# A change to a kernel

A Trainium2 kernel in Tile for eight cores. Each change is traced through the code before it is run; then its result is given, and at the end why.

## The inputs

From the reference program:

~~~python
D_MODEL = 1024
BATCH = 1
SEQ = 1024
DEPTH = 1
HEAD_DIM = 64
ATTN_HEADS = 8
ATTN_KV_HEADS = 2
ATTN_GROUP = ATTN_HEADS // ATTN_KV_HEADS
WINDOW = 128
ATTN_WIDTH = ATTN_HEADS * HEAD_DIM
ATTN_KV_WIDTH = ATTN_KV_HEADS * HEAD_DIM
RET_HEADS = 4
RET_HEAD_DIM = 128
RET_WIDTH = RET_HEADS * RET_HEAD_DIM
RET_CHUNK = 128
PEER_HEADS = 8
PEER_N_KEYS = 128
PEER_N_EXPERTS = PEER_N_KEYS * PEER_N_KEYS
PEER_QUERY_DIM = 256
PEER_HALF_DIM = PEER_QUERY_DIM // 2
PEER_TOPK = 16
PEER_BLOCK = 128
DEEPNORM_ALPHA = (2 * DEPTH) ** 0.25
DEEPNORM_BETA = (8 * DEPTH) ** -0.25
LN_EPS = 1e-5
GN_EPS = 1e-5
IN_SPLITS = (ATTN_WIDTH, ATTN_KV_WIDTH, ATTN_KV_WIDTH, RET_WIDTH, RET_WIDTH, RET_WIDTH, RET_WIDTH, D_MODEL, D_MODEL)
IN_WIDTH = sum(IN_SPLITS)
V_COLUMN_GROUPS = (2, 5)
kernel_name = "hybrid_swa_retention_peer_deepnorm"
_drawn_inputs = setup_float32
def setup_float32(seed: int = 0) -> dict:
    key = jax.random.key(0)
    ks = jax.random.split(key, 16)
    f32 = jnp.float32
    def normal(k, shape, scale):
        return jax.random.normal(k, shape, f32) * scale
    col_scale = np.concatenate([np.full((w,), DEEPNORM_BETA if i in V_COLUMN_GROUPS else 1.0, np.float32)
                                for i, w in enumerate(IN_SPLITS)])
    return {
        "x": normal(ks[0], (BATCH, SEQ, D_MODEL), 1.0),
        "w_in": normal(ks[1], (DEPTH, D_MODEL, IN_WIDTH), D_MODEL ** -0.5) * jnp.asarray(col_scale),
        "attn_sinks": normal(ks[2], (DEPTH, ATTN_HEADS), 0.5),
        "ret_gn_gain": 1.0 + normal(ks[3], (DEPTH, RET_WIDTH), 0.02),
        "w_attn_branch": normal(ks[4], (DEPTH, ATTN_WIDTH, D_MODEL), DEEPNORM_BETA * ATTN_WIDTH ** -0.5),
        "w_ret_branch": normal(ks[5], (DEPTH, RET_WIDTH, D_MODEL), DEEPNORM_BETA * RET_WIDTH ** -0.5),
        "w_out": normal(ks[6], (DEPTH, D_MODEL, D_MODEL), DEEPNORM_BETA * D_MODEL ** -0.5),
        "ln_mix_gain": 1.0 + normal(ks[7], (DEPTH, D_MODEL), 0.02),
        "ln_mix_bias": normal(ks[8], (DEPTH, D_MODEL), 0.02),
        "w_peer_query": normal(ks[9], (DEPTH, D_MODEL, PEER_HEADS * PEER_QUERY_DIM), D_MODEL ** -0.5),
        "peer_sub_keys": normal(ks[10], (DEPTH, 2, PEER_N_KEYS, PEER_HALF_DIM), PEER_HALF_DIM ** -0.5),
        "peer_down": normal(ks[11], (DEPTH, PEER_N_EXPERTS, D_MODEL), D_MODEL ** -0.5),
        "peer_up": normal(ks[12], (DEPTH, PEER_N_EXPERTS, D_MODEL), DEEPNORM_BETA),
        "ln_ffn_gain": 1.0 + normal(ks[13], (DEPTH, D_MODEL), 0.02),
        "ln_ffn_bias": normal(ks[14], (DEPTH, D_MODEL), 0.02),
    }
def setup_float32(seed=0):
    import zlib
    import numpy as np
    out = dict(_drawn_inputs(seed))
    spreads = {}
    factors = {'attn_sinks': 4.683, 'ret_gn_gain': 5.16, 'ln_ffn_gain': 2.741, 'ln_ffn_bias': 2.873}
    for name, (base, spread) in spreads.items():
        noise = np.random.default_rng([zlib.crc32(name.encode()), seed]).standard_normal(out[name].shape)
        drawn = base * np.exp(spread * noise) if base else spread * noise
        out[name] = __import__('jax').numpy.asarray(drawn.astype(out[name].dtype))
    for name, factor in factors.items():
        out[name] = (out[name] * factor).astype(out[name].dtype)
    return out
def setup_inputs():
    return {k: jnp.asarray(v).astype(jnp.bfloat16) for k, v in setup_float32(0).items()}
~~~

## The kernel

This version passes the check below. Parts that the changes do not touch are left out, as marked.

~~~python
import contextlib
import ml_dtypes
import numpy as np
import concourse.bass as bass
import concourse.tile as tile
from concourse import mybir
AF = mybir.ActivationFunctionType
ALU = mybir.AluOpType
AX = mybir.AxisListType
BF = mybir.dt.bfloat16
FH = mybir.dt.float16
F32 = mybir.dt.float32
U32 = mybir.dt.uint32
GRP = [list(range(8))]
ALPHA = 2.0 ** 0.25
EPS = 1e-5
def input_shard_spec():
    full = ("core_a", "core_b", "hbm")
    return {
        "peer_up": (None, full, None),
    }
def _tables():
# ... lines 23 to 44 left out
    sel = np.zeros((128, 24), np.float16)
# ... lines 46 to 49 left out
def kernel(tc, ins, outs):
# ... lines 51 to 62 left out
    NH = 3
    NC = 8 - NH
# ... lines 65 to 68 left out
    V, S, G, T, D = nc.vector, nc.scalar, nc.gpsimd, nc.tensor, nc.sync
    with tc.sbuf_pool(name="c", bufs=1) as gp, \
         tc.tile_pool(name="dr", bufs=1, space=bass.MemoryType.DRAM) as dp, \
# ... lines 72 to 75 left out
        def ps(dt=F32, shape=(128, 512)):
            return pq.tile(list(shape), dt, name="ps", tag="ps", bufs=8)
        ident = gp.tile([128, 128], BF, name="ident")
        S.dma_start(out=ident[:], in_=t_id[:, :])
        xall = cp.tile([128, 8, 1024], BF, name="xall", tag="w16")
        D.dma_start(out=xall[:, 0, :], in_=x_d[0, 0:128, :])
        winA = cp.tile([128, 8, 288], BF, name="winA")
# ... lines 83 to 85 left out
        xp = cp.tile([128, 1024], BF, name="xp", tag="xp")
        D.dma_start(out=xp[:], in_=x_d[0, bass.ds(prev * 128, 128), :])
        wkv = cp.tile([128, 8, 256], BF, name="wkv")
        D.dma_start(out=wkv[:], in_=win[:, :, 512:768])
        winB = cp.tile([128, 8, 320], BF, name="winB", tag="wB")
        D.dma_start(out=winB[:], in_=win[:, :, bass.ds(pid * 320 + 2304, 320)])
        identh = gp.tile([128, 128], FH, name="identh")
        D.dma_start(out=identh[:], in_=t_idh[:, :])
        tab3 = cp.tile([128, 3, 512], FH, name="tab3")
        D.dma_start(out=tab3[:], in_=t_tab[:, :, :, :].rearrange("p a h t -> p a (h t)"))
        nd = cp.tile([128, 256], BF, name="nd")
        D.dma_start(out=nd[:], in_=t_nd[bass.ds(pid, 1), :, :].rearrange("a p f -> (a p) f"))
        wts = cp.tile([128, 7, 4], FH, name="wts")
        D.dma_start(out=wts[:].rearrange("p m h -> p (m h)"), in_=t_w[bass.ds(pid, 1), :, :].rearrange("a p f -> (a p) f"))
        sink = cp.tile([128, 8], BF, name="sink")
        D.dma_start(out=sink[:], in_=ins["attn_sinks"][0:1, :].to_broadcast([128, 8]))
        gng = cp.tile([128, 512], BF, name="gng")
        D.dma_start(out=gng[:], in_=ins["ret_gn_gain"][0:1, :].to_broadcast([128, 512]))
        xc = cp.tile([128, 1024], BF, name="xc")
        D.dma_start(out=xc[:], in_=x_d[0, bass.ds(pid * 128, 128), :])
        lgr = cp.tile([16, 128], BF, name="lgr")
        D.dma_start(out=lgr[0:8, :], in_=ins["ln_mix_gain"][0].rearrange("(k p) -> k p", p=128))
        D.dma_start(out=lgr[8:16, :], in_=ins["ln_mix_bias"][0].rearrange("(k p) -> k p", p=128))
        sub = cp.tile([128, 2, 128], BF, name="sub")
        D.dma_start(out=sub[:], in_=ins["peer_sub_keys"][0].rearrange("a n d -> n a d"))
        wab = cp.tile([128, 4, 1024], BF, name="wab")
        D.dma_start(out=wab[:], in_=ins["w_attn_branch"][0].rearrange("(k p) n -> p k n", p=128))
        mhalf = gp.tile([128, 8], F32, name="mhalf")
        V.memset(mhalf[:], -0.5)
        hsA = cp.tile([128, 8, 288], FH, name="hsA")
        hsB = cp.tile([128, 8, 320], FH, name="hsB")
        hA = cp.tile([128, 8, 288], FH, name="hA")
        hB = cp.tile([128, 8, 320], FH, name="hB")
        ckv = cp.tile([128, 512], BF, name="ckv")
        ckva = cp.tile([128, 8, 512], BF, name="ckva")
        x1T = gp.tile([128, 8, 128], FH, name="x1T")
        x1A = gp.tile([128, 8, 8, 128], FH, name="x1A")
        with tc.collective(replica_groups=GRP, shared_outs=[hA[:], hB[:], ckva[:], x1A[:]], sems=4) as cc:
            xT = cp.tile([128, 8, 1024], BF, name="xT", tag="xT16")
            def tx(b):
                pt = ps(BF, (128, 8, 128))
                for k in range(8):
                    T.transpose(pt[:, k, :], xall[:, b, k * 128:(k + 1) * 128], ident[:])
                V.tensor_copy(xT[:, :, b * 128:(b + 1) * 128], pt[:])
            def mm_b(b, eng):
                p = ps()
                for k in range(8):
                    T.matmul(p[:, :320], xT[:, k, b * 128:(b + 1) * 128], winB[:, k, :], start=(k == 0), stop=(k == 7))
                eng(hsB[:, b, :], p[:, :320])
# ... lines 135 to 146 left out
            wrb = cp.tile([128, 4, 1024], BF, name="wrb")
# ... lines 148 to 151 left out
            idS = cp.tile([128, 8, 128], BF, name="idS")
            for h in range(8):
                V.tensor_scalar(idS[:, h, :], ident[:], 2.0 ** (-(h + 1)), None, op0=ALU.mult)
            nsk = cp.tile([128, 8], F32, name="nsk")
            V.tensor_scalar(nsk[:], sink[:], -1.0, None, op0=ALU.mult)
            xpT = cp.tile([128, 8, 128], BF, name="xpT")
# ... lines 158 to 162 left out
            kaT = cp.tile([128, 256], FH, name="kaT")
            vp = cp.tile([128, 128], FH, name="vp")
# ... lines 165 to 175 left out
            lgc = cp.tile([128, 16], F32, name="lgc")
            skT = gp.tile([128, 2, 128], BF, name="skT")
# ... lines 178 to 180 left out
            qv = cp.tile([128, 4, 2, 64], FH, name="qv")
            V.tensor_copy(qv[:], fa[:, 0:512].rearrange("p (g m d) -> p m g d", g=2, m=4))
            kdec = cp.tile([128, 512], FH, name="kdec")
# ... lines 184 to 189 left out
            qaT = cp.tile([128, 4, 128], FH, name="qaT")
# ... lines 191 to 198 left out
            wo = cp.tile([128, 8, 1024], BF, name="wo", tag="w16")
# ... lines 200 to 203 left out
            mx = cp.tile([128, 8], F32, name="mx")
            nmx = cp.tile([128, 8], F32, name="nmx")
            pr = cp.tile([128, 8, 256], FH, name="pr")
            sums = cp.tile([128, 8], F32, name="sums")
# ... lines 208 to 222 left out
            for hp in range(4):
# ... lines 224 to 230 left out
                if hp == 0:
                    qrT = cp.tile([128, 4, 128], FH, name="qrT")
                    V.tensor_scalar(qrT[:], pt[:, 0:4, :], 128.0 ** -0.5, None, op0=ALU.mult)
                    krT = cp.tile([128, 4, 128], FH, name="krT")
                    V.tensor_copy(krT[:], pt[:, 4:8, :])
            qrD = cp.tile([128, 4, 128], FH, name="qrD")
# ... lines 237 to 241 left out
            rP = cp.tile([128, 4, 128], FH, name="rP")
# ... lines 243 to 247 left out
            prT = cp.tile([128, 16, 128], FH, name="prT")
# ... lines 249 to 261 left out
            lng = cp.tile([128, 1024], BF, name="lng")
            D.dma_start(out=lng[:], in_=ins["ln_mix_gain"][0:1, :].to_broadcast([128, 1024]))
            lnb = cp.tile([128, 1024], BF, name="lnb")
            D.dma_start(out=lnb[:], in_=ins["ln_mix_bias"][0:1, :].to_broadcast([128, 1024]))
            wq = gp.tile([128, 8, 2048], BF, name="wq", tag="w32")
            for k in range(8):
                D.dma_start(out=wq[:, k, :], in_=ins["w_peer_query"][0, k * 128:(k + 1) * 128, :])
            for hd in range(8):
                kv = hd // 4
                for s in range(2):
                    va = vp[:, kv * 64:(kv + 1) * 64] if s == 0 else fa[:, 640 + kv * 64:640 + (kv + 1) * 64]
                    T.matmul(pav[:, hd * 64:(hd + 1) * 64], prT[:, hd * 2 + s, :], va, start=(s == 0), stop=(s == 1))
            esk = cp.tile([128, 8], F32, name="esk")
            V.tensor_tensor(esk[:], nmx[:], nsk[:], op=ALU.subtract)
            S.activation(esk[:], esk[:], AF.Exp)
            V.tensor_tensor(sums[:], sums[:], esk[:], op=ALU.add)
            rsum = cp.tile([128, 8], F32, name="rsum")
            V.reciprocal(rsum[:], sums[:])
            attn = cp.tile([128, 8, 64], FH, name="attn")
            V.tensor_tensor(attn[:], pav[:].rearrange("p (h d) -> p h d", h=8),
                            rsum[:].unsqueeze(2).to_broadcast([128, 8, 64]), op=ALU.mult)
            pro = ps()
            for h in range(4):
                hs = slice(h * 128, (h + 1) * 128)
                T.matmul(pro[:, hs], rP[:, h, :], vr[:, hs], start=True, stop=False)
                for m in range(7):
                    T.matmul(pro[:, hs], qrD[:, h, :], ckv4[:, m, :, h], start=False, stop=(m == 6))
            aT = cp.tile([128, 8, 128], FH, name="aT")
# ... lines 290 to 294 left out
            st = cp.tile([128, 4, 6], F32, name="st")
            mv = cp.tile([128, 4, 2], F32, name="mv")
# ... lines 297 to 300 left out
            rstd = cp.tile([128, 4], F32, name="rstd")
            V.tensor_scalar(rstd[:], mv[:, :, 1], EPS, None, op0=ALU.add)
            G.tensor_tensor(rstd[:], rstd[:], mhalf[:, 0:4], op=ALU.pow)
            tg = cp.tile([128, 512], FH, name="tg")
            S.activation(tg[:], fb[:, 0:512], AF.Tanh, scale=0.5)
            gsil = cp.tile([128, 512], F32, name="gsil")
            V.scalar_tensor_tensor(gsil[:], tg[:], 1.0, fb[:, 0:512], op0=ALU.add, op1=ALU.mult)
            V.scalar_tensor_tensor(gsil[:], gsil[:], 0.5, gng[:], op0=ALU.mult, op1=ALU.mult)
            tab = cp.tile([128, 2, 1024], F32, name="tab")
# ... lines 310 to 313 left out
            rn = cp.tile([128, 512], F32, name="rn")
            ret = cp.tile([128, 512], FH, name="ret")
# ... lines 316 to 329 left out
            mg = cp.tile([128, 1024], FH, name="mg")
            mgT = cp.tile([128, 8, 128], FH, name="mgT")
            for hf in range(2):
                fs = slice(hf * 512, (hf + 1) * 512)
                V.scalar_tensor_tensor(ta[:, fs], ta[:, fs], 1.0, pa[hf][:], op0=ALU.add, op1=ALU.mult)
            pb = [ps(), ps()]
            for hf in range(2):
                for c in range(4):
                    T.matmul(pb[hf][:], aT[:, 4 + c, :], wrb[:, c, hf * 512:(hf + 1) * 512], start=(c == 0), stop=(c == 3))
            for hf in range(2):
                fs = slice(hf * 512, (hf + 1) * 512)
                V.scalar_tensor_tensor(tb[:, fs], tb[:, fs], 1.0, pb[hf][:], op0=ALU.add, op1=ALU.mult)
                V.tensor_tensor(mg[:, fs], ta[:, fs], tb[:, fs], op=ALU.add)
                p = ps(FH, (128, 8, 128))
                for c in range(4):
                    T.transpose(p[:, c, :], mg[:, (hf * 4 + c) * 128:(hf * 4 + c + 1) * 128], identh[:])
                S.copy(mgT[:, hf * 4:hf * 4 + 4, :], p[:, 0:4, :])
            pz = [ps(), ps()]
            for kh in range(2):
# ... lines 349 to 351 left out
            z1 = cp.tile([128, 1024], F32, name="z1", tag="wB")
            s6 = cp.tile([128, 2, 6], F32, name="s6")
            for hf in range(2):
                fs = slice(hf * 512, (hf + 1) * 512)
                V.scalar_tensor_tensor(z1[:, fs], xc[:, fs], ALPHA, pz[hf][:], op0=ALU.mult, op1=ALU.add)
                V.bn_stats(s6[:, hf, :], z1[:, fs])
            m2 = cp.tile([128, 2], F32, name="m2")
            V.bn_aggr(m2[:], s6[:])
            r1 = cp.tile([128, 1], F32, name="r1")
            V.tensor_scalar(r1[:], m2[:, 1:2], EPS, None, op0=ALU.add)
            G.tensor_tensor(r1[:], r1[:], mhalf[:, 0:1], op=ALU.pow)
            nb = cp.tile([128, 1], F32, name="nb")
            V.scalar_tensor_tensor(nb[:], m2[:, 0:1], -1.0, r1[:], op0=ALU.mult, op1=ALU.mult)
            x1n = cp.tile([128, 1024], FH, name="x1n")
            S.activation(x1n[:, 512:1024], z1[:, 512:1024], AF.Identity, scale=r1[:], bias=nb[:])
            V.tensor_scalar(x1n[:, 0:512], z1[:, 0:512], m2[:, 0:1], r1[:], op0=ALU.subtract, op1=ALU.mult)
            for o in range(2):
# ... lines 369 to 371 left out
                for c in range(4):
                    k = o * 4 + c
                    if c < 3:
                        V.tensor_scalar(x1T[:, k, :], p[:, c, :], lgc[:, k:k + 1], lgc[:, 8 + k:9 + k], op0=ALU.mult, op1=ALU.add)
                    else:
                        S.activation(x1T[:, k, :], p[:, c, :], AF.Identity, scale=lgc[:, k:k + 1], bias=lgc[:, 8 + k:9 + k])
            cc.remote_dma_broadcast_einops(x1A[:], x1T[:], remote_sem=cc.sems[3], repeat="R p k t -> S p R k t")
            cc.wait_inc(cc.sems[3], 16, acquire=[x1A[:]])
        x1h = gp.tile([128, 1024], FH, name="x1h")
        G.tensor_tensor(x1h[:], x1n[:], lng[:], op=ALU.mult)
        G.tensor_tensor(x1h[:], x1h[:], lnb[:], op=ALU.add)
        io = gp.tile([128, 128, 16], FH, name="io")
        blk = gp.tile([128, 128], F32, name="blk")
        gb2 = gp.tile([128, 2, 128], BF, name="gb2")
        sel = gp.tile([128, 24], FH, name="sel")
        x1p = gp.tile([128, 8, 128], FH, name="x1p")
        pk3 = gp.tile([128, 3, 8, 16], FH, name="pk3")
        pT = gp.tile([128, 3, 128], FH, name="pT")
        x1d = dp.tile([128, 1024], FH, name="x1d")
        ed = dp.tile([128, 8, 16], U32, name="ed")
        gd = dp.tile([128, 8, 16], F32, name="gd")
        es1.close()
        p2 = es.enter_context(tc.sbuf_pool(name="p2", bufs=1, reuse_waits="tile"))
        pp = es.enter_context(tc.psum_pool(name="pp", bufs=1))
        def ps1(dt=F32, shape=(128, 512)):
            return pp.tile(list(shape), dt, name="ps1", tag="ps1", bufs=4)
        def ps2(dt=F32, shape=(128, 1024)):
            return pp.tile(list(shape), dt, name="ps2", tag="ps2", bufs=2)
        act = p2.tile([128, 16, NC, 128], FH, name="act")
        uw = p2.tile([128, 16, 1024], BF, name="uw")
        grv = [p2.tile([128, 8, 256], FH, name="grv%d" % c) for c in range(8)]
        yrv = [p2.tile([128, 8, 128], BF, name="yrv%d" % c, tag="yrv", bufs=8) for c in range(8)]
        orv = [t[:, :, 0:128].bitcast(BF) for t in grv]
        es3 = contextlib.ExitStack()
        p3 = es3.enter_context(tc.sbuf_pool(name="p3", bufs=1, reuse_waits="tile"))
        dsrc = ins["peer_down"][0].rearrange("(i j) d -> j i d", j=128)
        dst = []
        def load_down(q):
            t = p3.tile([128, 2, 1024], BF, name="dst%d" % q, tag="dst", bufs=4)
            D.dma_start(out=t[:], in_=dsrc[:, bass.ds(pid * 16 + q * 2, 2), :])
            dst.append(t)
        gate0 = p3.tile([128, 2, 1024], BF, name="gate0", tag="dst", bufs=4)
        V.tensor_copy(gate0[0:1, 0, 0:1], x1T[0:1, 7, 0:1])
        D.dma_start(out=gate0[:], in_=dsrc[:, bass.ds(pid * 16, 2), :])
        dst.append(gate0)
        for q in range(1, 4):
            load_down(q)
        qT = p3.tile([128, 16, 128], FH, name="qT")
        hs_ = p3.tile([128, 16, 128], F32, name="hs_", tag="hs")
        def query(g):
            p = ps1()
            for j in range(4):
                for k in range(8):
                    T.matmul(p[:, j * 128:(j + 1) * 128], wq[:, k, (g * 4 + j) * 128:(g * 4 + j + 1) * 128], x1T[:, k, :],
                             start=(k == 0), stop=(k == 7))
            S.copy(qT[:, g * 4:g * 4 + 4, :], p[:].rearrange("p (a t) -> p a t", a=4))
        def score(g):
            p = ps1()
            for j in range(4):
                T.matmul(p[:, j * 128:(j + 1) * 128], qT[:, g * 4 + j, :], skT[:, j % 2, :], start=True, stop=True)
            S.copy(hs_[:, g * 4:g * 4 + 4, :], p[:].rearrange("p (a t) -> p a t", a=4))
        query(0)
        query(1)
        score(0)
        query(2)
        score(1)
        query(3)
        score(2)
        score(3)
        dwT = gp.tile([128, 16, 8, 128], BF, name="dwT", tag="w32")
        def trans(i):
            p = ps1(BF, (128, 8, 128))
            for k in range(8):
                T.transpose(p[:, k, :], dst[i // 2][:, i % 2, k * 128:(k + 1) * 128], ident[:])
            S.copy(dwT[:, i, :, :], p[:])
            if i % 2 and i // 2 + 4 < 8:
                load_down(i // 2 + 4)
        def down(i):
            p = ps2()
            for hf in range(2):
                for k in range(8):
                    T.matmul(p[:, hf * 512:hf * 512 + 64 * NC], dwT[:, i, k, :], x1A[:, hf * 4:(hf + 1) * 4, k, 0:16 * NC],
                             start=(k == 0), stop=(k == 7))
            for hf in range(2):
                S.activation(act[:, i].rearrange("p c (r t) -> p r c t", r=8)[:, hf * 4:hf * 4 + 4],
                             p[:, hf * 512:hf * 512 + 64 * NC].rearrange("p (r c t) -> p r c t", r=4, c=NC), AF.Gelu)
        hv = p3.tile([128, 16, 16], F32, name="hv")
        hi = p3.tile([128, 16, 16], U32, name="hi")
        for sg in range(16):
            row = hs_[:, sg, :]
            V.max(hv[:, sg, 0:8], row)
            V.max_index(hi[:, sg, 0:8], hv[:, sg, 0:8], row)
            V.match_replace(row, hv[:, sg, 0:8], row, -3e38)
            V.max(hv[:, sg, 8:16], row)
            V.max_index(hi[:, sg, 8:16], hv[:, sg, 8:16], row)
        cand = p3.tile([128, 8, 112], F32, name="cand")
        hv4 = hv[:].rearrange("p (h a) s -> p h a s", a=2)
        V.tensor_tensor(cand[:, :, 0:64].rearrange("p h (a b) -> p h a b", a=4),
                        hv4[:, :, 0, 0:4].unsqueeze(3).to_broadcast([128, 8, 4, 16]),
                        hv4[:, :, 1, :].unsqueeze(2).to_broadcast([128, 8, 4, 16]), op=ALU.add)
        V.tensor_tensor(cand[:, :, 64:112].rearrange("p h (a b) -> p h a b", a=12),
                        hv4[:, :, 0, 4:16].unsqueeze(3).to_broadcast([128, 8, 12, 4]),
                        hv4[:, :, 1, 0:4].unsqueeze(2).to_broadcast([128, 8, 12, 4]), op=ALU.add)
        for i in range(8):
            trans(i)
        D.dma_start(out=x1d[:], in_=x1h[:])
        D.dma_start(out=x1p[:], in_=x1d[:].flatten().rearrange("(c p f) -> p c f", c=8, p=128))
        D.dma_start(out=io[:].rearrange("p a b -> p (a b)"), in_=t_io[0:1, :].to_broadcast([128, 2048]))
        D.dma_start(out=sel[:], in_=t_sel[:, :])
        D.dma_start(out=blk[:], in_=t_blk[:, :])
        for a, nm in ((0, "ln_ffn_gain"), (1, "ln_ffn_bias")):
            D.dma_start(out=gb2[:, a, :], in_=ins[nm][0].rearrange("(q f) -> q f", q=8).unsqueeze(0).to_broadcast([16, 8, 128]))
        usrc = ins["peer_up"][0].rearrange("(i j) d -> j i d", j=128)
        for b4 in range(4):
            D.dma_start(out=uw[:, b4 * 4:(b4 + 1) * 4, :], in_=usrc[:, b4 * 4:(b4 + 1) * 4, :])
        for i in range(6):
            down(i)
            trans(8 + i)
        tv = p3.tile([128, 8, 16], F32, name="tv")
        ti = p3.tile([128, 8, 16], U32, name="ti")
        for h in range(8):
            row = cand[:, h, :]
            V.max(tv[:, h, 0:8], row)
            V.max_index(ti[:, h, 0:8], tv[:, h, 0:8], row)
            V.match_replace(row, tv[:, h, 0:8], row, -3e38)
            V.max(tv[:, h, 8:16], row)
            V.max_index(ti[:, h, 8:16], tv[:, h, 8:16], row)
        gt = p3.tile([128, 8, 16], F32, name="gt")
        V.tensor_tensor(gt[:], tv[:], tv[:, :, 0:1].to_broadcast([128, 8, 16]), op=ALU.subtract)
        S.activation(gt[:], gt[:], AF.Exp)
        hie = p3.tile([128, 16, 16, 16], FH, name="hie", tag="hs")
        S.copy(hie[:].rearrange("p x s k -> p (x s) k"),
               hi[:].rearrange("p x s -> p (x s)").unsqueeze(2).to_broadcast([128, 256, 16]))
        ab = p3.tile([128, 4, 128], U32, name="ab")
        tif = ti[:].rearrange("p h k -> p (h k)")
        V.tensor_scalar(ab[:, 0, :], tif, 4, None, op0=ALU.logical_shift_right)
        V.tensor_scalar(ab[:, 1, :], tif, 15, None, op0=ALU.bitwise_and)
        V.tensor_scalar(ab[:, 2, :], tif, 2, None, op0=ALU.logical_shift_right)
        V.tensor_scalar(ab[:, 3, :], tif, 3, None, op0=ALU.bitwise_and)
        abf = p3.tile([128, 4, 128], F32, name="abf")
        V.tensor_copy(abf[:], ab[:])
        lo = p3.tile([128, 128], F32, name="lo")
        V.tensor_scalar(lo[:], abf[:, 0, :], 3.5, None, op0=ALU.is_gt)
        V.scalar_tensor_tensor(abf[:, 2, :], abf[:, 2, :], -12.0, abf[:, 0, :], op0=ALU.add, op1=ALU.subtract)
        V.tensor_tensor(abf[:, 3, :], abf[:, 3, :], abf[:, 1, :], op=ALU.subtract)
        V.tensor_tensor(abf[:, 2:4, :], abf[:, 2:4, :], lo[:].unsqueeze(1).to_broadcast([128, 2, 128]), op=ALU.mult)
        abh = p3.tile([128, 2, 8, 16], FH, name="abh")
        V.tensor_tensor(abh[:].rearrange("p a h k -> p a (h k)"), abf[:, 0:2, :], abf[:, 2:4, :], op=ALU.add)
        hie4 = hie[:].rearrange("p (h a) s k -> p a h s k", a=2)
        oh = p3.tile([128, 8, 16, 16], FH, name="oh")
        for a in range(2):
            V.tensor_tensor(oh[:], abh[:, a].unsqueeze(2).to_broadcast([128, 8, 16, 16]),
                            io[:, 0:16, :].unsqueeze(1).to_broadcast([128, 8, 16, 16]), op=ALU.is_equal)
            V.tensor_tensor(oh[:], oh[:], hie4[:, a], op=ALU.mult)
            for w in (8, 4, 2):
                V.tensor_tensor(oh[:, :, 0:w, :], oh[:, :, 0:w, :], oh[:, :, w:2 * w, :], op=ALU.add)
            V.tensor_tensor(pk3[:, a], oh[:, :, 0, :], oh[:, :, 1, :], op=ALU.add)
        ef = p3.tile([128, 8, 16], F32, name="ef")
        V.scalar_tensor_tensor(ef[:], pk3[:, 0], 128.0, pk3[:, 1], op0=ALU.mult, op1=ALU.add)
        eu = p3.tile([128, 8, 16], U32, name="eu")
        V.tensor_copy(eu[:], ef[:])
        D.dma_start(out=ed[:], in_=eu[:])
        gs = p3.tile([128, 8], F32, name="gs")
        V.tensor_reduce(gs[:], gt[:], axis=AX.X, op=ALU.add)
        V.reciprocal(gs[:], gs[:])
        V.tensor_tensor(gt[:], gt[:], gs[:].unsqueeze(2).to_broadcast([128, 8, 16]), op=ALU.mult)
        D.dma_start(out=gd[:], in_=gt[:])
        V.tensor_copy(pk3[:, 2], gt[:])
        for i in (6, 7):
            down(i)
            trans(8 + i)
        pt = ps1(FH, (128, 8, 128))
        for a in range(3):
            T.transpose(pt[:, a, :], pk3[:, a].rearrange("p h k -> p (h k)"), identh[:])
        V.tensor_copy(pT[:], pt[:, 0:3, :])
        es3.close()
        p4 = es.enter_context(tc.sbuf_pool(name="p4", bufs=1, reuse_waits="tile"))
        down(8)
        with tc.collective(replica_groups=GRP, shared_outs=[t[:] for t in grv + yrv], sems=24) as cc:
            xr, ei, gc, acc = {}, {}, {}, {}
            for c in range(NC, 8):
                cs = slice(c * 16, (c + 1) * 16)
                ei[c] = p4.tile([128, 16], U32, name="ei%d" % c)
                D.dma_start(out=ei[c][:], in_=ed[cs].rearrange("t h k -> h t k"))
                gc[c] = p4.tile([128, 16], F32, name="gc%d" % c)
                D.dma_start(out=gc[c][:], in_=gd[cs].rearrange("t h k -> h t k"))
                xr[c] = p4.tile([128, 1024], FH, name="xr%d" % c, tag="xr", bufs=2)
                D.dma_start(out=xr[c][:], in_=x1d[cs, :].unsqueeze(0).to_broadcast([8, 16, 1024]))
                acc[c] = p4.tile([128, 16], F32, name="acc%d" % c)
                V.memset(acc[c][:], 0.0)
            gbuf = {}
            def gather(c, k):
                t = p4.tile([128, 1024], BF, name="gb", tag="gb", bufs=5)
                G.indirect_dma_start(out=t[:], out_offset=None, in_=ins["peer_down"][0],
                                     in_offset=bass.IndirectOffsetOnAxis(ap=ei[c][:, k:k + 1], axis=0))
                gbuf[c, k] = t
            def dot(c, k):
                t = gbuf.pop((c, k))
                pd = p4.tile([128, 1024], FH, name="pd", tag="pd", bufs=2)
                V.tensor_tensor(pd[:], t[:], xr[c][:], op=ALU.mult)
                S.activation(pd[:], pd[:], AF.Copy, accum_out=acc[c][:, k:k + 1])
            def weigh(c):
                gl = p4.tile([128, 16], F32, name="gl", tag="gl", bufs=2)
                S.activation(gl[:], acc[c][:], AF.Gelu)
                V.tensor_tensor(gl[:], gl[:], gc[c][:], op=ALU.mult)
                L = p4.tile([128, 8, 16], FH, name="L", tag="L", bufs=2)
                V.tensor_tensor(L[:], gl[:].unsqueeze(1).to_broadcast([128, 8, 16]),
                                sel[:, 0:8].unsqueeze(2).to_broadcast([128, 8, 16]), op=ALU.mult)
                p = ps1()
                T.matmul(p[:, 0:16], L[:].rearrange("p h k -> p (h k)"), sel[:, 8:24], start=True, stop=True)
                V.tensor_copy(pT[:, 2, c * 16:(c + 1) * 16], p[:, 0:16])
            AB = {}
            def onehot(c):
                A = p4.tile([128, 128, 16], FH, name="A", tag="A", bufs=2)
                B = p4.tile([128, 128, 16], FH, name="B", tag="B", bufs=1)
                ts_ = slice(c * 16, (c + 1) * 16)
                bc = lambda a: pT[:, a, ts_].unsqueeze(1).to_broadcast([128, 128, 16])
                V.tensor_tensor(A[:], io[:], bc(0), op=ALU.is_equal)
                V.tensor_tensor(A[:], A[:], bc(2), op=ALU.mult)
                V.tensor_tensor(B[:], io[:], bc(1), op=ALU.is_equal)
                AB[c] = (A, B)
            def gates(c):
                A, B = AB.pop(c)
                gs_ = p4.tile([128, 8, 16, 16], FH, name="gs_", tag="gs_", bufs=2)
                gv = gs_[:].rearrange("p r i t -> p (r i) t")
                for t4 in range(4):
                    p = ps1()
                    for j in range(4):
                        t = t4 * 4 + j
                        T.matmul(p[:, j * 128:(j + 1) * 128], B[:, :, t], A[:, :, t], start=True, stop=True)
                    S.copy(gv[:, :, t4 * 4:(t4 + 1) * 4], p[:].rearrange("p (t i) -> p i t", t=4))
                cc.remote_dma_broadcast_einops(grv[c][:], gs_[:].rearrange("p r i t -> p r (i t)"),
                                               remote_sem=cc.sems[c], rearrange="R p S x -> S p R x")
                cc.wait_inc(cc.sems[c], 16, acquire=[grv[c][:]])
            def mult(c):
                a = act[:, :, c % NC, :].rearrange("p i (r t) -> p i r t", r=8)
                g = grv[c][:].rearrange("p r (i t) -> p i r t", i=16)
                if c < NC:
                    V.tensor_tensor(a, a, g, op=ALU.mult)
                else:
                    V.tensor_copy(a, g)
            ups = {}
            def up(c, dh):
                if dh == 0:
                    ups[c] = (ps2(), p4.tile([128, 1024], BF, name="part", tag="part", bufs=2))
                p, part = ups[c]
                ds_ = slice(dh * 512, (dh + 1) * 512)
                for i in range(16):
                    T.matmul(p[:, ds_], act[:, i, c % NC, :], uw[:, i, ds_], start=(i == 0), stop=(i == 15))
                (S.copy if dh == 0 else V.tensor_copy)(part[:, ds_], p[:, ds_])
                if dh:
                    cc.remote_dma_broadcast_einops(yrv[c][:], part[:], remote_sem=cc.sems[8 + c],
                                                   rearrange="R (S t) (c f) -> S (t c) R f", sizes=dict(c=8))
                    cc.wait_inc(cc.sems[8 + c], 16, acquire=[yrv[c][:]])
            fin = {}
            def finish_a(c):
                p = ps1()
                for r in range(8):
                    T.matmul(p[:, 0:128], ident[:], yrv[c][:, r, :], start=(r == 0), stop=(r == 7))
                z = p4.tile([128, 128], F32, name="z", tag="z", bufs=2)
                sq = p4.tile([128, 128], F32, name="sq", tag="sq", bufs=1)
                ss = p4.tile([128, 2], F32, name="ss", tag="ss", bufs=2)
                V.scalar_tensor_tensor(z[:], x1p[:, c, :], ALPHA, p[:, 0:128], op0=ALU.mult, op1=ALU.add, accum_out=ss[:, 0:1])
                S.activation(sq[:], z[:], AF.Square, accum_out=ss[:, 1:2])
                fin[c] = (z, ss)
            def finish_b(c):
                z, ss = fin.pop(c)
                pm = ps1()
                T.matmul(pm[:, 0:2], blk[:], ss[:], start=True, stop=True)
                mm = p4.tile([128, 2], F32, name="mm", tag="mm", bufs=2)
                V.tensor_copy(mm[:], pm[:, 0:2])
                vr_ = p4.tile([128, 1], F32, name="vr_", tag="vr_", bufs=2)
                V.scalar_tensor_tensor(vr_[:], mm[:, 0:1], mm[:, 0:1], mm[:, 1:2], op0=ALU.mult, op1=ALU.subtract)
                V.tensor_scalar(vr_[:], vr_[:], -1.0, EPS, op0=ALU.mult, op1=ALU.add)
                G.tensor_tensor(vr_[:], vr_[:], mhalf[:, 0:1], op=ALU.pow)
                V.tensor_scalar(z[:], z[:], mm[:, 0:1], vr_[:], op0=ALU.subtract, op1=ALU.mult)
                V.tensor_tensor(z[:], z[:], gb2[:, 0, :], op=ALU.mult)
                ob = p4.tile([128, 128], BF, name="ob", tag="ob", bufs=2)
                V.tensor_tensor(ob[:], z[:], gb2[:, 1, :], op=ALU.add)
                cc.remote_dma_broadcast_einops(orv[c], ob[:], remote_sem=cc.sems[16 + c], repeat="R p f -> S p R f")
                cc.wait_inc(cc.sems[16 + c], 16, acquire=[orv[c]])
                D.dma_start(out=out[0].flatten().rearrange("(r c p f) -> c p r f", r=8, c=8, p=128)[c], in_=orv[c])
            jobs = []
            for c in range(NC, 8):
                jobs += [("dot", c, k) for k in range(16)] + [("fin", c)]
            gq = [(c, k) for c in range(NC, 8) for k in range(16)]
            def feed(n):
                for _ in range(n):
                    if gq:
                        gather(*gq.pop(0))
            def work(n):
                for _ in range(n):
                    if not jobs:
                        return
                    j = jobs.pop(0)
                    if j[0] == "dot":
                        dot(j[1], j[2])
                        feed(1)
                    else:
                        weigh(j[1])
                        onehot(j[1])
                        return
            feed(5)
            onehot(0)
            down(9)
            down(10)
            gates(0)
            onehot(1)
            down(11)
            gates(1)
            onehot(2)
            work(3)
            down(12)
            gates(2)
            onehot(3)
            work(3)
            down(13)
            gates(3)
            onehot(4)
            down(14)
            work(3)
            gates(4)
            down(15)
            mult(0)
            ready = NC
            for c in range(8):
                up(c, 0)
                if c:
                    finish_a(c - 1)
                if c + 1 < 8:
                    mult(c + 1)
                work(5)
                up(c, 1)
                if c:
                    finish_b(c - 1)
                work(5)
                while ready in AB:
                    gates(ready)
                    ready += 1
            finish_a(7)
            finish_b(7)
~~~

## The check

Each version is built for the chip and then run in the instruction-level simulator with its race detector on. The run must end, and the outputs must be finite and agree with the reference within bounds. A version can fail by a data race, a semaphore race, a deadlock, NaN or inf, wrong values, a read of memory that it has not written, or a refusal by the build. The simulator fills memory that was never written with NaN and refuses most reads of bytes that still belong to an earlier tile. Tile gives a tile its slot at its first write; tiles of one tag take their slots in the order in which the code first writes them, while other ready work may be reordered; a deadlock over slots is found when the kernel is built.

## Change 1, to the kernel above

~~~diff
--- before.py
+++ after.py
@@ -407,45 +407,42 @@
         dsrc = ins["peer_down"][0].rearrange("(i j) d -> j i d", j=128)
         dst = []
         def load_down(q):
-            t = p3.tile([128, 2, 1024], BF, name="dst%d" % q, tag="dst", bufs=4)
+            t = p3.tile([128, 2, 1024], BF, name="dst%d" % q, tag="dst", bufs=3)
             D.dma_start(out=t[:], in_=dsrc[:, bass.ds(pid * 16 + q * 2, 2), :])
             dst.append(t)
-        gate0 = p3.tile([128, 2, 1024], BF, name="gate0", tag="dst", bufs=4)
+        gate0 = p3.tile([128, 2, 1024], BF, name="gate0", tag="dst", bufs=3)
         V.tensor_copy(gate0[0:1, 0, 0:1], x1T[0:1, 7, 0:1])
         D.dma_start(out=gate0[:], in_=dsrc[:, bass.ds(pid * 16, 2), :])
         dst.append(gate0)
-        for q in range(1, 4):
+        for q in range(1, 3):
             load_down(q)
         qT = p3.tile([128, 16, 128], FH, name="qT")
         hs_ = p3.tile([128, 16, 128], F32, name="hs_", tag="hs")
-        def query(g):
+        def query(h):
             p = ps1()
-            for j in range(4):
+            for j in range(2):
                 for k in range(8):
-                    T.matmul(p[:, j * 128:(j + 1) * 128], wq[:, k, (g * 4 + j) * 128:(g * 4 + j + 1) * 128], x1T[:, k, :],
+                    T.matmul(p[:, j * 128:(j + 1) * 128], wq[:, k, (h * 2 + j) * 128:(h * 2 + j + 1) * 128], x1T[:, k, :],
                              start=(k == 0), stop=(k == 7))
-            S.copy(qT[:, g * 4:g * 4 + 4, :], p[:].rearrange("p (a t) -> p a t", a=4))
-        def score(g):
+            S.copy(qT[:, h * 2:h * 2 + 2, :], p[:, 0:256].rearrange("p (a t) -> p a t", a=2))
+        def score(h):
             p = ps1()
-            for j in range(4):
-                T.matmul(p[:, j * 128:(j + 1) * 128], qT[:, g * 4 + j, :], skT[:, j % 2, :], start=True, stop=True)
-            S.copy(hs_[:, g * 4:g * 4 + 4, :], p[:].rearrange("p (a t) -> p a t", a=4))
+            for j in range(2):
+                T.matmul(p[:, j * 128:(j + 1) * 128], qT[:, h * 2 + j, :], skT[:, j, :], start=True, stop=True)
+            S.copy(hs_[:, h * 2:h * 2 + 2, :], p[:, 0:256].rearrange("p (a t) -> p a t", a=2))
         query(0)
-        query(1)
-        score(0)
-        query(2)
-        score(1)
-        query(3)
-        score(2)
-        score(3)
+        for h in range(1, 8):
+            query(h)
+            score(h - 1)
+        score(7)
         dwT = gp.tile([128, 16, 8, 128], BF, name="dwT", tag="w32")
         def trans(i):
             p = ps1(BF, (128, 8, 128))
             for k in range(8):
                 T.transpose(p[:, k, :], dst[i // 2][:, i % 2, k * 128:(k + 1) * 128], ident[:])
             S.copy(dwT[:, i, :, :], p[:])
-            if i % 2 and i // 2 + 4 < 8:
-                load_down(i // 2 + 4)
+            if i % 2 and i // 2 + 3 < 8:
+                load_down(i // 2 + 3)
         def down(i):
             p = ps2()
             for hf in range(2):
@@ -457,13 +454,19 @@
                              p[:, hf * 512:hf * 512 + 64 * NC].rearrange("p (r c t) -> p r c t", r=4, c=NC), AF.Gelu)
         hv = p3.tile([128, 16, 16], F32, name="hv")
         hi = p3.tile([128, 16, 16], U32, name="hi")
-        for sg in range(16):
-            row = hs_[:, sg, :]
-            V.max(hv[:, sg, 0:8], row)
-            V.max_index(hi[:, sg, 0:8], hv[:, sg, 0:8], row)
-            V.match_replace(row, hv[:, sg, 0:8], row, -3e38)
-            V.max(hv[:, sg, 8:16], row)
-            V.max_index(hi[:, sg, 8:16], hv[:, sg, 8:16], row)
+        def top16(rows, vals, idxs):
+            for r, v in zip(rows, vals):
+                V.max(v[:, 0:8], r)
+            for r, v, x in zip(rows, vals, idxs):
+                V.max_index(x[:, 0:8], v[:, 0:8], r)
+            for r, v in zip(rows, vals):
+                V.match_replace(r, v[:, 0:8], r, -3e38)
+            for r, v in zip(rows, vals):
+                V.max(v[:, 8:16], r)
+            for r, v, x in zip(rows, vals, idxs):
+                V.max_index(x[:, 8:16], v[:, 8:16], r)
+        for sg in range(0, 16, 2):
+            top16([hs_[:, sg + u, :] for u in range(2)], [hv[:, sg + u, :] for u in range(2)], [hi[:, sg + u, :] for u in range(2)])
         cand = p3.tile([128, 8, 112], F32, name="cand")
         hv4 = hv[:].rearrange("p (h a) s -> p h a s", a=2)
         V.tensor_tensor(cand[:, :, 0:64].rearrange("p h (a b) -> p h a b", a=4),
@@ -484,24 +487,20 @@
         usrc = ins["peer_up"][0].rearrange("(i j) d -> j i d", j=128)
         for b4 in range(4):
             D.dma_start(out=uw[:, b4 * 4:(b4 + 1) * 4, :], in_=usrc[:, b4 * 4:(b4 + 1) * 4, :])
-        for i in range(6):
+        for i in range(8):
             down(i)
             trans(8 + i)
+        down(8)
         tv = p3.tile([128, 8, 16], F32, name="tv")
         ti = p3.tile([128, 8, 16], U32, name="ti")
-        for h in range(8):
-            row = cand[:, h, :]
-            V.max(tv[:, h, 0:8], row)
-            V.max_index(ti[:, h, 0:8], tv[:, h, 0:8], row)
-            V.match_replace(row, tv[:, h, 0:8], row, -3e38)
-            V.max(tv[:, h, 8:16], row)
-            V.max_index(ti[:, h, 8:16], tv[:, h, 8:16], row)
+        for h in range(0, 8, 2):
+            top16([cand[:, h + u, :] for u in range(2)], [tv[:, h + u, :] for u in range(2)], [ti[:, h + u, :] for u in range(2)])
         gt = p3.tile([128, 8, 16], F32, name="gt")
         V.tensor_tensor(gt[:], tv[:], tv[:, :, 0:1].to_broadcast([128, 8, 16]), op=ALU.subtract)
         S.activation(gt[:], gt[:], AF.Exp)
         hie = p3.tile([128, 16, 16, 16], FH, name="hie", tag="hs")
-        S.copy(hie[:].rearrange("p x s k -> p (x s) k"),
-               hi[:].rearrange("p x s -> p (x s)").unsqueeze(2).to_broadcast([128, 256, 16]))
+        for a in range(2):
+            S.copy(hie[:, a * 8:a * 8 + 8], hi[:].rearrange("p (h a) s -> p a h s", a=2)[:, a].unsqueeze(3).to_broadcast([128, 8, 16, 16]))
         ab = p3.tile([128, 4, 128], U32, name="ab")
         tif = ti[:].rearrange("p h k -> p (h k)")
         V.tensor_scalar(ab[:, 0, :], tif, 4, None, op0=ALU.logical_shift_right)
@@ -517,15 +516,13 @@
         V.tensor_tensor(abf[:, 2:4, :], abf[:, 2:4, :], lo[:].unsqueeze(1).to_broadcast([128, 2, 128]), op=ALU.mult)
         abh = p3.tile([128, 2, 8, 16], FH, name="abh")
         V.tensor_tensor(abh[:].rearrange("p a h k -> p a (h k)"), abf[:, 0:2, :], abf[:, 2:4, :], op=ALU.add)
-        hie4 = hie[:].rearrange("p (h a) s k -> p a h s k", a=2)
-        oh = p3.tile([128, 8, 16, 16], FH, name="oh")
-        for a in range(2):
-            V.tensor_tensor(oh[:], abh[:, a].unsqueeze(2).to_broadcast([128, 8, 16, 16]),
-                            io[:, 0:16, :].unsqueeze(1).to_broadcast([128, 8, 16, 16]), op=ALU.is_equal)
-            V.tensor_tensor(oh[:], oh[:], hie4[:, a], op=ALU.mult)
-            for w in (8, 4, 2):
-                V.tensor_tensor(oh[:, :, 0:w, :], oh[:, :, 0:w, :], oh[:, :, w:2 * w, :], op=ALU.add)
-            V.tensor_tensor(pk3[:, a], oh[:, :, 0, :], oh[:, :, 1, :], op=ALU.add)
+        oh = p3.tile([128, 16, 16, 16], FH, name="oh")
+        V.tensor_tensor(oh[:], abh[:].rearrange("p a h k -> p (a h) k").unsqueeze(2).to_broadcast([128, 16, 16, 16]),
+                        io[:, 0:16, :].unsqueeze(1).to_broadcast([128, 16, 16, 16]), op=ALU.is_equal)
+        V.tensor_tensor(oh[:], oh[:], hie[:], op=ALU.mult)
+        for w in (8, 4, 2):
+            V.tensor_tensor(oh[:, :, 0:w, :], oh[:, :, 0:w, :], oh[:, :, w:2 * w, :], op=ALU.add)
+        V.tensor_tensor(pk3[:, 0:2].rearrange("p a h k -> p (a h) k"), oh[:, :, 0, :], oh[:, :, 1, :], op=ALU.add)
         ef = p3.tile([128, 8, 16], F32, name="ef")
         V.scalar_tensor_tensor(ef[:], pk3[:, 0], 128.0, pk3[:, 1], op0=ALU.mult, op1=ALU.add)
         eu = p3.tile([128, 8, 16], U32, name="eu")
@@ -537,16 +534,14 @@
         V.tensor_tensor(gt[:], gt[:], gs[:].unsqueeze(2).to_broadcast([128, 8, 16]), op=ALU.mult)
         D.dma_start(out=gd[:], in_=gt[:])
         V.tensor_copy(pk3[:, 2], gt[:])
-        for i in (6, 7):
-            down(i)
-            trans(8 + i)
+        down(9)
+        down(10)
         pt = ps1(FH, (128, 8, 128))
         for a in range(3):
             T.transpose(pt[:, a, :], pk3[:, a].rearrange("p h k -> p (h k)"), identh[:])
         V.tensor_copy(pT[:], pt[:, 0:3, :])
         es3.close()
         p4 = es.enter_context(tc.sbuf_pool(name="p4", bufs=1, reuse_waits="tile"))
-        down(8)
         with tc.collective(replica_groups=GRP, shared_outs=[t[:] for t in grv + yrv], sems=24) as cc:
             xr, ei, gc, acc = {}, {}, {}, {}
             for c in range(NC, 8):
@@ -568,17 +563,23 @@
             def dot(c, k):
                 t = gbuf.pop((c, k))
                 pd = p4.tile([128, 1024], FH, name="pd", tag="pd", bufs=2)
-                V.tensor_tensor(pd[:], t[:], xr[c][:], op=ALU.mult)
-                S.activation(pd[:], pd[:], AF.Copy, accum_out=acc[c][:, k:k + 1])
-            def weigh(c):
+                if k % 4 == 3:
+                    V.scalar_tensor_tensor(pd[:], t[:], 1.0, xr[c][:], op0=ALU.mult, op1=ALU.mult, accum_out=acc[c][:, k:k + 1])
+                else:
+                    V.tensor_tensor(pd[:], t[:], xr[c][:], op=ALU.mult)
+                    S.activation(pd[:], pd[:], AF.Copy, accum_out=acc[c][:, k:k + 1])
+            Ls = {}
+            def weigh_a(c):
                 gl = p4.tile([128, 16], F32, name="gl", tag="gl", bufs=2)
                 S.activation(gl[:], acc[c][:], AF.Gelu)
                 V.tensor_tensor(gl[:], gl[:], gc[c][:], op=ALU.mult)
                 L = p4.tile([128, 8, 16], FH, name="L", tag="L", bufs=2)
                 V.tensor_tensor(L[:], gl[:].unsqueeze(1).to_broadcast([128, 8, 16]),
                                 sel[:, 0:8].unsqueeze(2).to_broadcast([128, 8, 16]), op=ALU.mult)
+                Ls[c] = L
+            def weigh_b(c):
                 p = ps1()
-                T.matmul(p[:, 0:16], L[:].rearrange("p h k -> p (h k)"), sel[:, 8:24], start=True, stop=True)
+                T.matmul(p[:, 0:16], Ls.pop(c)[:].rearrange("p h k -> p (h k)"), sel[:, 8:24], start=True, stop=True)
                 V.tensor_copy(pT[:, 2, c * 16:(c + 1) * 16], p[:, 0:16])
             AB = {}
             def onehot(c):
@@ -651,62 +652,69 @@
                 cc.remote_dma_broadcast_einops(orv[c], ob[:], remote_sem=cc.sems[16 + c], repeat="R p f -> S p R f")
                 cc.wait_inc(cc.sems[16 + c], 16, acquire=[orv[c]])
                 D.dma_start(out=out[0].flatten().rearrange("(r c p f) -> c p r f", r=8, c=8, p=128)[c], in_=orv[c])
-            jobs = []
-            for c in range(NC, 8):
-                jobs += [("dot", c, k) for k in range(16)] + [("fin", c)]
-            gq = [(c, k) for c in range(NC, 8) for k in range(16)]
+            todo = [(c, k) for c in range(NC, 8) for k in range(16)]
+            gq = list(todo)
+            stage = {}
             def feed(n):
                 for _ in range(n):
                     if gq:
                         gather(*gq.pop(0))
-            def work(n):
+            def dots(n):
                 for _ in range(n):
-                    if not jobs:
-                        return
-                    j = jobs.pop(0)
-                    if j[0] == "dot":
-                        dot(j[1], j[2])
+                    if todo:
+                        c, k = todo.pop(0)
+                        dot(c, k)
                         feed(1)
-                    else:
-                        weigh(j[1])
-                        onehot(j[1])
-                        return
+                        if k == 15:
+                            stage[c] = 0
+            def advance_pe():
+                for c in list(stage):
+                    if stage[c] == 1:
+                        weigh_b(c)
+                        onehot(c)
+                        stage[c] = 2
+                    elif stage[c] == 2:
+                        gates(c)
+                        del stage[c]
+            def advance_dve():
+                for c in list(stage):
+                    if stage[c] == 0:
+                        weigh_a(c)
+                        stage[c] = 1
             feed(5)
             onehot(0)
-            down(9)
-            down(10)
+            down(11)
             gates(0)
             onehot(1)
-            down(11)
+            down(12)
             gates(1)
             onehot(2)
-            work(3)
-            down(12)
+            dots(2)
+            down(13)
             gates(2)
             onehot(3)
-            work(3)
-            down(13)
+            dots(2)
+            down(14)
             gates(3)
             onehot(4)
-            down(14)
-            work(3)
+            dots(2)
+            down(15)
             gates(4)
-            down(15)
             mult(0)
-            ready = NC
             for c in range(8):
+                advance_pe()
                 up(c, 0)
                 if c:
                     finish_a(c - 1)
                 if c + 1 < 8:
                     mult(c + 1)
-                work(5)
+                advance_dve()
+                dots(4)
+                advance_pe()
                 up(c, 1)
                 if c:
                     finish_b(c - 1)
-                work(5)
-                while ready in AB:
-                    gates(ready)
-                    ready += 1
+                advance_dve()
+                dots(4)
             finish_a(7)
             finish_b(7)
~~~

### Trace

1. The hunks, in diff order:
 - `dst` ring: `bufs=4` becomes 3, two preloads after `gate0`, reload offset 3.
 - `query`/`score`: eight passes of two 128-column groups, tag `ps1`, into `qT` and `hs_`.
 - `top16`: stage-wise pairs of rows in `hs_`, `hv`, `hi`, later `cand`, `tv`, `ti`.
 - `down`/`trans` loop to 8 trips, and `down(8)`, `down(9)`, `down(10)` move earlier.
 - `hie` is stored in (a h) order by two `S.copy`; `oh` grows to [128, 16, 16, 16].
 - `dot`: for `k % 4 == 3` one `scalar_tensor_tensor` with `accum_out`.
 - `weigh` splits into `weigh_a` and `weigh_b`, joined by `Ls`.
 - The driver: `jobs`, `work` and `ready` go; `dots`, `stage`, `advance_pe`, `advance_dve` come. It decides the order of `gates(5..7)` against `mult(5..7)`, so `grv`, `act` and `cc.sems[5..7]`.

2. `dst` ring. Does any `trans` meet a missing or overwritten slot? The list starts as gate0, q1, q2. `trans(1)` appends 3 after its reads of entry 0, `trans(3)` appends 4, `trans(5)` 5, `trans(7)` 6, `trans(9)` 7; at 11, 5 + 3 = 8 stops. `trans(15)` uses `dst[7]`. Each reload reuses the slot whose two transposes were already written, so no slot cycle forms.

3. Space in p3. One `dst` slot is 2 × 1024 × 2 = 4096 bytes, removed. `oh` goes from 8 × 16 × 16 × 2 = 4096 to 8192. The sum is unchanged.

4. `query`/`score`. `query(0)` takes weight blocks 0 and 1, `query(4)` blocks 8 and 9, `query(7)` blocks 14 and 15. `score(h)` uses `skT[:, j, :]`, the same halves as `j % 2` before. Does the second group's `start` damage the first in the shared bank? The Trainium skill's PSUM page says the first-matmul flag clears bits over the bank, not data; group 0 has finished all eight k before group 1 starts. Only columns 0:256 are read, all written. `wq` is fully read before `trans(0)` claims `w32`.

5. `top16`. For rows 0 and 1: both maxima, both index searches, both replacements, then second maxima and indices. Does interleaving spoil a row? Each row still sees max, index, replace, max, index in that order, and the rows are disjoint. Tile tracks the replacement's write before the later reads. The last pairs, sg 14 and 15 and h 6 and 7, stay in bounds.

6. One-hot layout. `hi` viewed as a, h, s at fixed a gives [128, 8, 16], broadcast over k to [128, 8, 16, 16], matching `hie[:, a*8:a*8+8]`. `abh` merges to a*8 + h and `pk3[:, 0:2]` merges the same way, so row 9 means a = 1, h = 1 in all three. The `io[:, 0:16, :]` broadcast has shape [128, 16, 16, 16]. `hie` takes tag `hs` at 16 × 256 × 2 = 8192 bytes, the size of `hs_`, after the last `hs_` read. This closes.

7. `down` order. `down(8)` follows `trans(15)`, so `dwT[8..10]` are written. The calls 0..7, 8, 9, 10, 11, ..., 15 each occur once before `mult(0)`. `act` is complete there.

8. `dot` on VectorE. `pd`, `t` and `xr` lie in SBUF, the accumulator column is F32, and columns 3, 7, 11, 15 go to VectorE while the others stay on ScalarE. `acc` was zeroed, so either overwrite or add leaves the dot product, provided the accumulator sums. `finish_a` shows the accumulator with `op1=ALU.add` only; the printed code does not settle how it combines under `op1=ALU.mult`. The Trainium skill does not say, so no fault is claimed.

9. `weigh_a`/`weigh_b`. Who writes `Ls[c]`? `weigh_a` at stage 0 stores it, `weigh_b` at stage 1 pops it. `L` has two slots and one chunk at a time is between the halves, so the ring closes.

10. Driver, chunk 5. Three `dots(2)` give 6 dots; each trip adds up to 8. After trip 0 the count is 14. Trip 1's first `dots(4)` covers 14 to 17, and index 15 sets `stage[5] = 0`. The late `advance_dve` of trip 1 runs `weigh_a(5)`. Trip 2 opens with `weigh_b(5)` and `onehot(5)`; its middle `advance_pe` runs `gates(5)`. `mult(5)` comes in trip 4. Safe.

11. Chunk 6. After trip 2 the count is 30. Trip 3's first batch passes index 31, so `stage[6] = 0`; its late `advance_dve` weighs it. Trip 4 opens with `weigh_b(6)` and `onehot(6)`, and its middle runs `gates(6)`. `mult(6)` sits in trip 5. Safe, by half a trip plus one `up`.

12. Chunk 7. After trip 4 the count is 6 + 5 × 8 = 46. Trip 5's first batch does indices 46 and 47, and sets `stage[7] = 0`. The middle `advance_pe` of trip 5 finds stage 0 and does nothing. The late `advance_dve` runs `weigh_a(7)`, stage 1. Trip 6 opens with `advance_pe`: `weigh_b(7)`, `onehot(7)`, stage 2; the `elif` bars `gates(7)` in the same call. Then `up(6, 0)`, `finish_a(5)`, and `if c + 1 < 8: mult(c + 1)` issues `mult(7)`. Only the later `advance_pe` of trip 6 calls `gates(7)`.

13. Does anything fill `grv[7]` before that `mult(7)`? `mult(7)` takes the branch `V.tensor_copy(a, g)` with `g = grv[7]`. The only write to `grv[c]` is the broadcast in `gates(c)`, and its only acquire is `cc.wait_inc(cc.sems[c], 16, acquire=[grv[c][:]])`, both later in program order. Dependency tracking cannot order a read behind a write that comes after it in the code; it orders the reverse. The old driver called `gates` while `ready in AB`: 9 dots beforehand and ten calls per trip placed it earlier. So the read finds bytes of p2 that no instruction of this kernel has written under that name; the earlier phase's pools were closed with `es1.close()`, so they may be an older tile's or untouched.

14. Could scheduling rescue it? VectorE may run the copy at another moment, but the recorded order keeps read before write on the same core. A peer's broadcast landing early would be unordered with the read, a possible race that depends on timing. If the read were let through, `up(7, ...)` would carry stale or NaN values into `yrv[7]` and the outputs.

15. `feed` and ring `gb`: five gathers ahead, then one per dot, in the order of `todo`; no fault.

16. The certain fault is `mult(7)` reading `grv[7]` ahead of `gates(7)`; it holds on every schedule and on all cores. The race with a peer's write and the NaN downstream are consequences ranked behind it. The forecast is a failure as a read of memory not yet written.

Verdict before the run: it reads memory that it has not written, or goes out of bounds (chance of passing: 3 in 100).

### Result

The version read memory that it had not written, or went out of bounds.

~~~text
concourse.bass_interp.WorkerFailure: Worker process crashed during simulation: 1 (exit code 1), 2 (exit code 1), 3 (exit code 1), 4 (exit code 1), 5 (exit code 1), 6 (exit code 1), 7 (exit code 1), 8 (exit code 1)
Worker 1 raised RuntimeError: Attempt to read data for sbuf tensor grv7_813 (id: 93) accessed memory that's potentially conflicting with
- xT_162 (line 124, id: 31)
(The other workers' errors are in this exception's `raised`, and on stderr.)
~~~

## Trying a fix

Steps 12 and 13 found it: worker 1's `grv7_813` (id 93) is the tile `mult(7)` copies before `gates(7)`; its bytes still belong to `xT_162` (id 31). Chunk 7 needs 48 dots by the end of trip 4, but has 46, so the prelude must supply two more.

~~~diff
--- before.py
+++ after.py
@@ -690,9 +690,9 @@
             gates(1)
             onehot(2)
-            dots(2)
+            dots(3)
             down(13)
             gates(2)
             onehot(3)
-            dots(2)
+            dots(3)
             down(14)
             gates(3)
~~~

With 8 dots first, chunks 5, 6 and 7 finish at the ends of trips 0, 2 and 4. `gates(5)`, `gates(6)` and `gates(7)` then open trips 2, 4 and 6, each before its `mult`. Space and ring order stay the same, and `gates` of each chunk precedes the next `onehot`. What remains is a fault the crash hid, above all the `accum_out` sum under `op1=ALU.mult`; a pass is likely. Chance of passing: 87 in 100.

The patched version passed the check.

The run confirms that eight early dots let every `gates` precede its `mult`; it was not run on a chip. The patch cures the fault and keeps the whole change, adding one dot before `down(13)` and one before `down(14)`, so that two more dots precede the loop and the dots behind them move up by one or two places. It has no slack: 8 + 5 × 8 is exactly 48, so by the count either line alone would leave 47 and the fault. No other place needs mending.

## Why change 1 failed

The rule comes from the code, plus one settled fact: `cc.wait_inc` executes nothing here and makes this core's later reads and writes of its `acquire` buffers wait, not its earlier ones. A read written before `gates(c)` therefore waits for nothing from it.

Before the change, the inner loop `while ready in AB` ended each trip and issued `gates` in the same trip as `onehot`. By the count of its jobs, `gates(7)` closed trip 4, well ahead of `mult(7)`.

A chip would be harmed: by the code `V.tensor_copy(a, g)` takes stale bytes as gate values and `up(7, ...)` multiplies them.

The trace in hindsight. The forecast was right. Step 12 decided it by counting the dots and placing `mult(7)` between the two `advance_pe` calls of trip 6; step 13 gave the consequence. Three clauses of step 13 are wrong, without effect on the forecast. The broadcast in `gates(c)` is not the only write to the bytes of `grv[c]`, nor its `cc.wait_inc` the only acquire: `orv[c]` is a view of them, and `finish_b(c)` broadcasts into it and acquires it, but after `mult(c)`. The old driver's ten per trip was only an upper limit on jobs, since `work` returns after a `fin` job. The accumulator under `op1=ALU.mult`, left open in step 8, stands unchanged in the patched version, so the simulator check accepts it. The run stopped before it could show whether the possible race in step 14 exists; in the patched version every `gates` precedes its `mult`, so it is absent there.

To carry over. When a driver that runs stages "when ready" is replaced by one stage per call, count for each chunk in which trip, and where in that trip, its producing call (`gates`) is issued, and compare that with the fixed place of its reader (`mult`).
